# A change to a kernel

A Trainium2 kernel in raw Bass. Each change is traced through the code before it is run; then its result is given, and at the end why.

## The inputs

From the reference program:

~~~python
D_MODEL = 1024
BATCH = 1
SEQ = 2048
DEPTH = 1
DEC_BATCH = 8
DEC_SEQ = 4
PAST_LEN = 2048
PAGE_SIZE = 128
C_CONV = 512
CONV_W = 31
N_HEADS = 8
N_KV_HEADS = 4
HEAD_DIM = 64
Q_PER_KV = N_HEADS // N_KV_HEADS
ATTN_W = N_HEADS * HEAD_DIM
N_IDX_HEADS = 8
IDX_DIM = 64
TOPK_MAX = 256
Q_BLOCK = 128
N_GROUPS = 4
EXP_PER_GROUP = 8
N_EXPERTS = N_GROUPS * EXP_PER_GROUP
EXPERT_TOP_K = 2
D_EXPERT = 256
MOE_BLOCK = 128
DN_ALPHA = (2 * DEPTH) ** 0.25
DN_BETA = (8 * DEPTH) ** -0.25
LN_EPS = 1e-5
SPLIT_SIZES = (C_CONV, C_CONV, N_HEADS * HEAD_DIM, N_KV_HEADS * HEAD_DIM, N_KV_HEADS * HEAD_DIM,
               N_IDX_HEADS * IDX_DIM, IDX_DIM, N_IDX_HEADS, 2 * D_MODEL)
N_IN = sum(SPLIT_SIZES)
SPLIT_POINTS = tuple(np.cumsum(SPLIT_SIZES)[:-1].tolist())
kernel_name = 'hybrid_conformer_dsa_hmoe_step'
~~~

The reference program's inputs, by name, type and shape:

~~~text
x_prompt: float32 [1, 2048, 1024]
x_sample: float32 [8, 4, 1024]
cache_k: float32 [1, 160, 128, 4, 64]
cache_v: float32 [1, 160, 128, 4, 64]
cache_kidx: float32 [1, 160, 128, 64]
state_conv: float32 [1, 8, 30, 512]
page_table: int32 [8, 16]
w_in: float32 [1, 1024, 4680]
b_in: float32 [1, 4680]
conv_w: float32 [1, 31, 512]
conv_b: float32 [1, 512]
conv_ln_g: float32 [1, 512]
conv_ln_b: float32 [1, 512]
w_conv_out: float32 [1, 512, 1024]
w_attn_out: float32 [1, 512, 1024]
w_out: float32 [1, 1024, 1024]
ln1_g: float32 [1, 1024]
ln1_b: float32 [1, 1024]
router_group_w: float32 [1, 1024, 4]
router_group_b: float32 [1, 4]
router_expert_w: float32 [1, 1024, 32]
router_expert_b: float32 [1, 32]
w_gate: float32 [1, 32, 1024, 256]
w_up: float32 [1, 32, 1024, 256]
w_down: float32 [1, 32, 256, 1024]
ln2_g: float32 [1, 1024]
ln2_b: float32 [1, 1024]
~~~

## The kernel

This version passes the check below. Parts that the changes do not touch are left out, as marked.

~~~python
from contextlib import ExitStack
import concourse.bass as bass
from concourse import mybir
F32 = mybir.dt.float32
I32 = mybir.dt.int32
ALU = mybir.AluOpType
ACT = mybir.ActivationFunctionType
AX = mybir.AxisListType
P = 128
D = 1024
KD = D // P
T = 2048
DB, DS = 8, 4
S = DB * DS
TT = T + S
NT = T // P
# ... lines 17 to 25 left out
LN_EPS = 1e-5
ALPHA = 2.0 ** 0.25
# ... lines 28 to 32 left out
        self.eng, self.sem, self.count = eng, sem, 0
    def link(self, ins):
        self.count += 1
        ins.then_inc(self.sem, 1)
        self.eng.wait_ge(self.sem, self.count)
# ... lines 38 to 62 left out
    def sem(self, name):
        self.sems.append(self.nc.alloc_semaphore(self.tag + name))
        return self.sems[-1]
# ... lines 66 to 126 left out
    at = 0
# ... lines 128 to 167 left out
def front(nc, c, arena, early, edges, kT, kiT, later, wi_tok):
# ... lines 169 to 171 left out
    with Phase(nc, "p_") as ph:
# ... lines 173 to 186 left out
        xt = arena[:, 0:9 * D].rearrange("p (i d) -> p i d", d=D)
# ... lines 188 to 225 left out
        both = ph.ps("kvw", [P, 2, 512])
# ... lines 227 to 229 left out
        x_loaded = [ph.sem(f"x_loaded{j}") for j in range(9)]
# ... lines 231 to 238 left out
        ones_made, sum_ready, mean_full, centred, squared, sum2_ready, var_full, var_kept, rstd_ready, diag_ready, rstd_full, scaled, y_done = (
            ph.sem(n) for n in ("ones_made", "sum_ready", "mean_full", "centred", "squared", "sum2_ready", "var_full", "var_kept", "rstd_ready", "diag_ready", "rstd_full", "scaled", "y_done"))
# ... lines 241 to 268 left out
        with ph.block() as block:
            @block.sync
            def _(sp):
# ... lines 272 to 277 left out
                def tokens(half, j):
# ... lines 279 to 282 left out
                    sp.dma_start(xt[0:rows_in(half, j), j, :], src).then_inc(x_loaded[j], 16)
# ... lines 284 to 347 left out
            def _(pool):
# ... lines 349 to 359 left out
                def rstd(q):
# ... lines 361 to 364 left out
                    m.then_inc(rstd_ready, 1)
# ... lines 366 to 369 left out
                for n, half, slot, blk, col, rows, kind in BLOCKS:
# ... lines 371 to 376 left out
                    nc.gpsimd.tensor_tensor(w_lo[:, slot], w[:, slot], w_hi[:, slot].bitcast(F32), ALU.subtract).then_inc(w_split[slot], 1)
# ... lines 378 to 413 left out
            def _(pe):
                def turn(half, j):
                    i = 2 * (8 * half + j)
                    n = rows_in(half, j)
                    pe.wait_ge(x_loaded[j], 16 * (half + 1 if j < 8 else 1))
# ... lines 419 to 459 left out
                def last_rows():
                    pe.wait_ge(u_ready, 1)
                    pe.wait_ge(e_kept, len(STEPS))
                    for b in range(CB):
                        nc.tensor.matmul(kw[0:HIST, b * P:(b + 1) * P], uh[:, b, T // 2:T // 2 + HIST], c.ident[:], start=True, stop=True)
                    for b in range(CB):
                        m = nc.tensor.matmul(kw[S:2 * S, b * P:(b + 1) * P], unew[:, b, :], c.ident[:], start=True, stop=True)
                    m.then_inc(u_turned, 1)
# ... lines 468 to 569 left out
            def _(act):
# ... lines 571 to 577 left out
                def evict(n, tb):
# ... lines 579 to 589 left out
                    nc.scalar.activation(into[0:rows, tb * width:(tb + 1) * width], bank(n, tb)[0:rows, 0:width], func,
                                         bias=c.cols[0:rows, blk:blk + 1]).then_inc(acc_kept, 1)
# ... lines 592 to 624 left out
                def early_count(p):
# ... lines 626 to 640 left out
                    for k, t in enumerate(EARLY_GROUPS[g]):
                        i = EARLY_COL[t]
                        act.wait_ge(e_counted, 3 * p + k + 1)
                        nc.scalar.activation(e_side[:, i:i + 1], e_count[:, r, i:i + 1], ACT.Sign, bias=e_bound[:, i:i + 1], scale=-1.0).then_inc(e_sided, 1)
# ... lines 645 to 663 left out
                def later_narrow(p):
# ... lines 665 to 668 left out
                    nc.scalar.activation(l_side[:, i:i + 1], l_count[:, r, i:i + 1], ACT.Sign, bias=l_bound[:, i:i + 1], scale=-1.0).then_inc(l_sided, 1)
# ... lines 670 to 723 left out
            def _(dve):
                ch = Chain(dve, s_chain)
                def turn(half, j):
                    i, n = 2 * (8 * half + j), rows_in(half, j)
                    for h in range(2):
                        dve.wait_ge(x_hi_done, i + h + 1)
                        at = slice(j * P, j * P + n)
                        nc.vector.tensor_tensor(x_lo[:, 4 * h:4 * h + 4, at], turn_bank[(i + h) % 4].rearrange("p (k t) -> p k t", k=4)[:, :, 0:n],
                                                x_hi[:, 4 * h:4 * h + 4, at].bitcast(F32), ALU.subtract).then_inc(x_kept, 1)
# ... lines 733 to 753 left out
                def convolve(half, b):
# ... lines 755 to 770 left out
                    dve.sem_inc(conv_done, 1)
# ... lines 772 to 796 left out
                def diagonals(q):
                    half, width, y, mem = part(q)
                    dve.wait_ge(rstd_ready, q + 1)
# ... lines 800 to 948 left out
    def __init__(self, ph, n, rows=P):
# ... lines 950 to 967 left out
    ch.link(nc.vector.tensor_scalar(sure, score, high, None, ALU.is_gt, ALU.add, accum_out=need))
# ... lines 969 to 1113 left out
        self.scores, self.dots, self.turns, self.halves = {}, {}, {}, {}
# ... lines 1115 to 1169 left out
def attend_prompt(nc, c, early, edges, kT, kiT, later, wi_tok):
    at = Counts()
    with Phase(nc, "q_") as ph:
# ... lines 1173 to 1229 left out
        with ph.block() as block:
# ... lines 1231 to 1593 left out
            def _(pool):
# ... lines 1595 to 1600 left out
                def narrow(j, r):
# ... lines 1602 to 1605 left out
                    nc.gpsimd.tensor_scalar(mid[:, j % 4, r + 1:r + 2], mid[:, j % 4, r:r + 1], step[:, j % 2:j % 2 + 1], width[:, j % 4, r + 1:r + 2],
                                            ALU.add, ALU.subtract).then_inc(mid_ready[j % 2], 1)
                def bounds(j):
# ... lines 1609 to 1618 left out
                    pool.sem_inc(bound_ready, 1)
# ... lines 1620 to 1630 left out
                def gather(unit):
                    pool.wait_ge(exp_done, 2 * LAST_GATHERS + unit + 1)
                    if unit == 0:
                        pool.wait_ge(relu_used, len(at.halves))
# ... lines 1635 to 1671 left out
    at = [c.late[:, i * D:(i + 1) * D] for i in (0, 1, 2, 3, 4, 6, 7)]
# ... lines 1673 to 1679 left out
        at = c.late[:, 5 * D:6 * D]
# ... lines 1681 to 1704 left out
NTL = NT + 1
# ... lines 1706 to 1754 left out
def prepare(nc, c, mem, y_s, room, branch_weights, first):
    with Phase(nc, "n_") as ph:
# ... lines 1757 to 1766 left out
        part = ph.sb("part", [S, 1], I32)
# ... lines 1768 to 1795 left out
        with ph.block() as block:
# ... lines 1797 to 1840 left out
            def _(pe):
# ... lines 1842 to 1876 left out
                def sums():
                    pe.wait_ge(dots_kept, 5)
                    pe.wait_ge(sel_ready, 2)
                    for g in range(2):
                        for n, (k0, w) in enumerate(CHUNKS[0:4]):
# ... lines 1882 to 1887 left out
                def turn(u):
                    pe.wait_ge(k_loaded[u % KR], 16 * (u // KR + 1))
                    for gh in range(2):
# ... lines 1891 to 1893 left out
                        elif e >= 3:
# ... lines 1895 to 1944 left out
            def _(act):
# ... lines 1946 to 1959 left out
                def keep(u):
# ... lines 1961 to 1964 left out
                    elif u % 4 == 0:
                        act.wait_ge(dots_full, 16 * j + 16)
                    nc.scalar.copy(kT[:, j % 2, u % 4, 1, :], ptk[(2 * u + 1) % 5][:]).then_inc(kept[1], 1)
                def count(r):
                    act.wait_ge(mid_ready, r + 1)
                    nc.scalar.activation(junk, mem.sc[:], ACT.Sign, bias=mem.th.mid[:], scale=-1.0, accum_out=mem.th.count[:]).then_inc(counted, 1)
# ... lines 1971 to 1987 left out
            def _(dve):
# ... lines 1989 to 1996 left out
                def queries():
                    for x in range(2):
                        half = slice(x * HD, (x + 1) * HD)
# ... lines 2000 to 2004 left out
                    dve.sem_inc(q_ready, 1)
# ... lines 2006 to 2017 left out
                def keep(u):
# ... lines 2019 to 2022 left out
                    elif u % 4 == 0:
# ... lines 2024 to 2039 left out
                def bounds():
# ... lines 2041 to 2046 left out
                    dve.sem_inc(mid_ready, 1)
                def narrow(r):
                    dve.wait_ge(counted, r + 1)
                    search_round(ch, nc.vector, mem.th, [(0, 1, SIGNS_LEFT, ALU.is_le)])
                    dve.sem_inc(mid_ready, 1)
# ... lines 2052 to 2081 left out
def mix(nc, c, mem, y_s, room, wc, wa, branch_weights, first, logits, pk):
    NB = T // 512
    items = [ORDER[4 * b:4 * b + 4] if b < LAST_BLOCK else ORDER[4 * b:] for b in range(NB)]
    with Phase(nc, "x2_") as ph:
        wo = room
        sm = ph.sb("sm", [P, LS])
        gain, bias = ph.sb("gain", [P, D]), ph.sb("bias", [P, D])
# ... lines 2089 to 2102 left out
        mT = c.shared[:, 2 * D:2 * D + (KD - NR) * 512].rearrange("p (k t) -> p k t", k=KD - NR)
        xt = c.late[:, 5 * D:6 * D]
        x1 = c.late[:, 6 * D:8 * D].rearrange("p (i d) -> p i d", i=2)
        x1T = c.shared[:, D:2 * D].rearrange("p (k t) -> p k t", k=KD)
        stats, mv, eps = ph.sb("stats", [P, 2, 6]), ph.sb("mv", [P, 2]), ph.sb("eps", [P, 1])
# ... lines 2108 to 2122 left out
        top, negmax, total, part = ph.sb("top", [P, 2, len(CHUNKS)]), ph.sb("negmax", [P, 2]), ph.sb("total", [P, 2]), ph.sb("part", [P, NKV])
        AB = ph.ps("AB", [P, 4, 512])
        pB = [AB[:, 2 + i, :] for i in range(2)]
        pC = ph.ps("C", [P, 2, 512])
        pX, pS = ph.ps("X", [P, 512]), ph.ps("S", [P, 512])
        o_weights, affine, made, x_loaded = (ph.sem(n) for n in ("o_weights", "affine", "made", "x_loaded"))
        x1_stored = [ph.sem(f"x1_stored{i}") for i in range(2)]
        ab_full, m_done, c_full, c_kept, var_ready, rstd_ready, x1_ready, x_full, x_kept, r_full, r_kept, s_chain = (
            ph.sem(n) for n in ("ab_full", "m_done", "c_full", "c_kept", "var_ready", "rstd_ready", "x1_ready", "x_full", "x_kept", "r_full", "r_kept",
                                "chain"))
        sm_loaded, mask_ready, mask_full, mask_used, max_ready, exp_done, p_turned, p_kept, v_used, vnew_loaded, pv_done, so_ready, so_turned, so_kept = (
            ph.sem(n) for n in ("sm_loaded", "mask_ready", "mask_full", "mask_used", "max_ready", "exp_done", "p_turned", "p_kept", "v_used", "vnew_loaded",
                                "pv_done", "so_ready", "so_turned", "so_kept"))
        gs_loaded, gs_turned, gs_kept, sb_full, prod_done, st_full, ms_done = (
            ph.sem(n) for n in ("gs_loaded", "gs_turned", "gs_kept", "sb_full", "prod_done", "st_full", "ms_done"))
        v_loaded = [ph.sem(f"v_loaded{i}") for i in range(2)]
# ... lines 2139 to 2150 stand in the diff
        def step_of(start, n, pos):
            for g in range(2):
                if pos is not None and start[g] <= pos < start[g] + n[g]:
                    return g, pos - start[g]
            return None
# ... lines 2156 to 2162 left out
        with ph.block() as block:
            @block.sync
            def _(sp):
# ... lines 2166 to 2176 left out
                def residual(n):
                    t = ORDER[n]
                    if n:
                        sp.wait_ge(c_kept, n)
                    src = c.xp[t * P:t * P + P, :] if t < NT else c.xs
                    sp.dma_start(xt[0:rows_of(t), :], src).then_inc(x_loaded, 16)
                def store(n):
                    t = ORDER[n]
                    r = rows_of(t)
                    sp.wait_ge(x1_ready, n + 1)
                    sp.dma_start(c.x1[t * P:t * P + r, :], x1[0:r, n % 2, :]).then_inc(x1_stored[n % 2], 16)
# ... lines 2188 to 2191 left out
                for b in range(NB):
                    for f in range(2, KD):
                        if f + GS - 2 < KD:
# ... lines 2195 to 2197 left out
                        if b == 0 and f == 3:
                            sp.dma_start(wo[:], w_out[:, NR:KD]).then_inc(o_weights, 16)
# ... lines 2200 to 2216 left out
                    for m, t in enumerate(items[b]):
# ... lines 2218 to 2234 left out
                sp.wait_ge(x1_stored[0], 16 * (NT // 2 + 1))
                sp.wait_ge(x1_stored[1], 16 * (NT // 2))
            @block.gpsimd
            def _(pool):
# ... lines 2239 to 2275 left out
                for b in range(NB):
                    for f in range(KD):
                        if b == 0 and f == NR:
# ... lines 2279 to 2282 left out
                            pool.dma_start(gain[:], c.inp["ln1_g"].to_broadcast([P, D])).then_inc(affine, 16)
                            pool.dma_start(bias[:], c.inp["ln1_b"].to_broadcast([P, D])).then_inc(affine, 16)
# ... lines 2285 to 2287 left out
                            for q in range(4):
                                rows = slice(q * S, (q + 1) * S)
# ... lines 2290 to 2295 left out
                    for m, t in enumerate(items[b]):
                        r = rows_of(t)
                        sample(place_of(b, m, 0))
                        pool.wait_ge(var_ready, n + 1)
                        nc.gpsimd.tensor_tensor(mv[0:r, 1:2], mv[0:r, 1:2], eps[0:r], ALU.pow).then_inc(rstd_ready, 1)
# ... lines 2301 to 2303 left out
            def _(pe):
                def mask_chunk(g, i):
# ... lines 2306 to 2310 left out
                    if g and i == 0:
                        pe.wait_ge(r_kept, 8)
# ... lines 2313 to 2352 left out
                def turn_gates():
                    pe.wait_ge(gs_loaded, 16)
                    for j in range(4):
                        for q in range(4):
                            m = nc.tensor.matmul(pB[0][32 * q:32 * q + 32, j * P:(j + 1) * P], gs[:, 4 * q + j, :], c.ident[:], start=True, stop=True)
                            if j == 3:
                                m.then_inc(gs_turned, 1)
                def sample_branches():
# ... lines 2361 to 2363 left out
                    for k in range(CB):
                        for q in range(4):
                            x, w = ((y_s[:, k, :], wc), (oT_s[:, k, :], wa))[q // 2]
                            h = q % 2
                            m = nc.tensor.matmul(pB[0][32 * q:32 * q + 32, :], x, w[:, k, h * 512:(h + 1) * 512], start=(k == 0), stop=(k == CB - 1))
                            if k == CB - 1:
                                m.then_inc(sb_full, 1)
                def turn_products():
                    pe.wait_ge(prod_done, 1)
                    for q in range(4):
                        if q:
                            pe.wait_ge(st_full, q)
                        for j in range(4):
                            rows = slice(32 * q, 32 * q + 32)
                            at = 256 * (q // 2) + 32 * (4 * (q % 2) + j)
                            m = nc.tensor.matmul(pB[0][:, at:at + S], prod_s[rows, j * P:(j + 1) * P], c.ident[rows, rows], start=True, stop=True)
# ... lines 2380 to 2398 left out
                def branch(b, f):
# ... lines 2400 to 2406 left out
                    for k in range(CB):
                        m = nc.tensor.matmul(pB[f % 2], wa[:, k, f * P:(f + 1) * P], oT[:, k, :], start=(k == 0), stop=(k == CB - 1))
                    m.then_inc(ab_full, 1)
                def out(n, h, part=slice(0, KD)):
                    t = ORDER[n]
                    r, s = rows_of(t), t % 4
                    if h == 0 and n >= 2 and part.start == 0:
                        pe.wait_ge(c_kept, n - 1)
                    if h == 0 and t == NT and part.start == 0:
                        pe.wait_ge(ms_done, 2)
                    at, half = slice(s * P, s * P + r), slice(h * 512, (h + 1) * 512)
                    for k in range(NR)[part]:
                        hi, lo = (mT_hi[:, k, at], mT_lo[:, k, at]) if t < NT else (ms_hi[:, k], ms_lo[:, k])
                        nc.tensor.matmul(sums_of(n)[0:r, h, :], hi, wo_hi[:, k, half], start=(k == 0), stop=False)
                        nc.tensor.matmul(sums_of(n)[0:r, h, :], hi, wo_lo[:, k, half], start=False, stop=False)
                        nc.tensor.matmul(sums_of(n)[0:r, h, :], lo, wo_hi[:, k, half], start=False, stop=False)
                    for k in range(max(NR, part.start), part.stop):
                        x = mT[:, k - NR, at] if t < NT else mT_s[:, k, :]
# ... lines 2425 to 2433 stand in the diff
                        if n == 8:
                            pe.wait_ge(mask_used, 7)
                    else:
                        pe.wait_ge(x_kept, 2 * n + (1 if turned_into(n, 1) is pX else 0))
                    for k in range(4):
                        m = nc.tensor.transpose(turned_into(n, h)[:, k * P:k * P + r], x1[0:r, n % 2, (4 * h + k) * P:(4 * h + k + 1) * P], c.ident[0:r, 0:r])
                    m.then_inc(x_full, 1)
                def route(n):
                    r = rows_of(ORDER[n])
# ... lines 2443 to 2448 stand in the diff
                def join(n):
                    r = rows_of(ORDER[n])
                    if n == 0:
                        pe.wait_ge(halves_made, 4)
                    pe.wait_ge(halves_kept, 2 * n + 2)
                    nc.tensor.matmul(pX[0:r, P:P + NL], halves_T[:, 0:r], pick_halves, start=True, stop=True).then_inc(r_full, 1)
                pe.wait_ge(c.wa_loaded, 16 * CB)
                n = 0
                for b in range(NB):
                    for f in range(KD):
                        branch(b, f)
                        if b and f == 0:
                            route(n - 2)
# ... lines 2462 to 2475 left out
                    for m, t in enumerate(items[b]):
                        out(n, 0, slice(0, NR))
                        if m == 0:
                            out(n, 1, slice(0, NR))
# ... lines 2480 to 2484 left out
                        out(n, 0, slice(NR, KD))
# ... lines 2486 to 2488 left out
                        out(n, 1, slice(NR if m == 0 else 0, KD))
# ... lines 2490 to 2501 left out
            def _(act):
                def sample(pos):
                    for r in rounds_at(pos):
                        if r:
                            act.wait_ge(mid_ready, r)
                        nc.scalar.activation(sure, mem.sc[:], ACT.Sign, bias=mem.th.mid[:], scale=-1.0, accum_out=mem.th.count[:]).then_inc(counted, 1)
                    if step_of(EXP_AT, (1, 1), pos):
                        g = step_of(EXP_AT, (1, 1), pos)[0]
                        act.wait_ge(max_ready, g + 1)
                        nc.scalar.activation(sm[:], sm[:], ACT.Exp, bias=negmax[:, g:g + 1], scale=SM_SCALE, accum_out=total[:, g:g + 1]).then_inc(exp_done, 1)
# ... lines 2512 to 2520 left out
                    if step_of(OT_AT, (1, 1), pos):
                        g = step_of(OT_AT, (1, 1), pos)[0]
                        act.wait_ge(so_turned, 2 * g + 2)
                        for x in range(2):
                            half = slice(x * HD, (x + 1) * HD)
                            src = pS[half, 0:P].rearrange("d (b k x q) -> d x k b q", b=4, k=CB, x=2)[:, x]
                            nc.scalar.copy(oT_s[half, :, 16 * g:16 * g + 16].rearrange("d k (b q) -> d k b q", b=4), src).then_inc(so_kept, 1)
                    if pos == GATES_AT:
                        act.wait_ge(gs_turned, 4)
                        nc.scalar.copy(gates_s, pB[0]).then_inc(gs_kept, 1)
# ... lines 2531 to 2537 left out
                def keep(n, h):
                    r = rows_of(ORDER[n])
                    act.wait_ge(x_full, 2 * n + h + 1)
# ... lines 2541 to 2553 left out
                for b in range(NB):
                    for f in range(KD):
# ... lines 2556 to 2569 left out
                    for m, t in enumerate(items[b]):
# ... lines 2571 to 2583 left out
            def _(dve):
# ... lines 2585 to 2587 left out
                def end_search():
# ... lines 2589 to 2591 left out
                    dve.sem_inc(edges_ready, 1)
                def tally():
# ... lines 2594 to 2596 left out
                    ch.link(nc.vector.scalar_tensor_tensor(part_edge, part_sc, part_edges[:, 0:1], part_sure, ALU.is_ge, ALU.subtract))
                    ch.link(nc.vector.tensor_tensor_scan(part_run, part_edge, part_edge, 0.0, ALU.add, ALU.max))
                    dve.sem_inc(tallied, 1)
                def choose():
# ... lines 2601 to 2605 left out
                    dve.sem_inc(parts_masked, 1)
                def mask_chunk(g, i):
# ... lines 2608 to 2613 left out
                    dve.sem_inc(mask_used, 1)
                    if i == 4:
                        nc.vector.tensor_scalar(negmax[:, g:g + 1], top[:, g, i:i + 1], -SM_SCALE, None, ALU.mult).then_inc(max_ready, 1)
                def normalise(g):
# ... lines 2618 to 2626 left out
                    dve.sem_inc(so_ready, 1)
                def sample(pos):
                    for r in rounds_at(pos):
                        dve.wait_ge(counted, r + 1)
                        search_round(ch, nc.vector, th, [(0, 1, SIGNS_LEFT, ALU.is_le)])
                        dve.sem_inc(mid_ready, 1)
# ... lines 2633 to 2642 left out
                    if pos == SBRANCH_AT:
                        dve.wait_ge(gs_kept, 1)
                        dve.wait_ge(sb_full, 4)
                        nc.vector.tensor_tensor(prod_s, pB[0], gates_s, ALU.mult).then_inc(prod_done, 1)
                def split_weights(k):
                    dve.wait_ge(wo_hi_done, k + 1)
                    nc.vector.tensor_tensor(wo_lo[:, k], wo_raw[:, k], wo_hi[:, k].bitcast(F32), ALU.subtract).then_inc(wo_split, 1)
                for k in range(NR):
                    split_weights(k)
                def split(b, f):
                    dve.wait_ge(m_hi_done, NR * b + f + 1)
                    nc.vector.tensor_tensor(mT_lo[:, f], raw[:, f % 2], mT_hi[:, f].bitcast(F32), ALU.subtract).then_inc(m_split, 1)
                def logit(n):
                    t = ORDER[n]
# ... lines 2657 to 2662 stand in the diff
                        i = 8 * b + f
                        dve.wait_ge(g_loaded[i % GS], 48 * (i // GS + 1))
                        ch.mark(nc.vector.tensor_tensor(t1[:], conv_b[i % GS], gates[i % GS][:, 0, :], ALU.mult))
                        if 1 <= f <= NR:
                            split(b, f - 1)
                        dve.wait_ge(ab_full, i + 1)
                        if f == 0 and b:
                            dve.wait_ge(c_full, 4 * b)
# ... lines 2671 to 2673 left out
                        ch.link(nc.vector.tensor_tensor(dst, pB[f % 2], gates[i % GS][:, 1, :], ALU.mult))
# ... lines 2675 to 2677 left out
                        if b and f == 5:
                            logit(n - 1)
                            dve.wait_ge(made, 2)
                            dve.wait_ge(r_kept, n)
# ... lines 2682 to 2684 left out
                        dve.wait_ge(m_done, i + 1)
                    for m, t in enumerate(items[b]):
                        r = rows_of(t)
                        if m >= 2:
                            logit(n - 2)
                        if m == 4:
# ... lines 2691 to 2696 stand in the diff
                        if n >= 2:
                            dve.wait_ge(x1_stored[n % 2], 16 * (n // 2))
                            dve.wait_ge(x_full, 2 * (n - 1))
                        z, o = xt[0:r, :], x1[0:r, n % 2, :]
                        ch.link(nc.vector.scalar_tensor_tensor(o, z, ALPHA, sums_of(n)[0:r].rearrange("p h n -> p (h n)"), ALU.mult, ALU.add))
                        dve.sem_inc(c_kept, 1)
                        for h in range(2):
                            ch.mark(nc.vector.bn_stats(stats[0:r, h, :], o[:, h * 512:(h + 1) * 512]))
                        ch.sync()
                        ch.link(nc.vector.bn_aggr(mv[0:r, :], stats[0:r].rearrange("p h s -> p (h s)")))
                        nc.vector.tensor_scalar(mv[0:r, 1:2], mv[0:r, 1:2], LN_EPS, None, ALU.add).then_inc(var_ready, 1)
                        sample(place_of(b, m, 1))
                        if STURN_AT == place_of(b, m, 1):
                            dve.wait_ge(st_full, 4)
                            ch.link(nc.vector.tensor_copy(mT_s.rearrange("p k t -> p (k t)"), pB[0][:, 0:256]))
                            nc.vector.tensor_tensor(mT_s.rearrange("p k t -> p (k t)"), mT_s.rearrange("p k t -> p (k t)"), pB[0][:, 256:512], ALU.add).then_inc(ms_done, 1)
                            dve.wait_ge(ms_done, 1)
                            ch.link(nc.vector.tensor_copy(ms_hi[:], mT_s[:, 0:NR]))
                            nc.vector.tensor_tensor(ms_lo[:], mT_s[:, 0:NR], ms_hi[:].bitcast(F32), ALU.subtract).then_inc(ms_done, 1)
                        dve.wait_ge(rstd_ready, n + 1)
                        ch.link(nc.vector.tensor_scalar(o, o, mv[0:r, 0:1], mv[0:r, 1:2], ALU.subtract, ALU.mult))
                        if n == 0:
                            dve.wait_ge(affine, 64)
                        ch.link(nc.vector.tensor_tensor(o, o, gain[0:r, :], ALU.mult))
                        ch.link(nc.vector.tensor_tensor(o, o, bias[0:r, :], ALU.add))
                        dve.sem_inc(x1_ready, 1)
                        n += 1
                logit(n - 2)
                dve.wait_ge(r_kept, n - 1)
                for stage in range(3):
                    pick(ch, nc, logits, pk, wk, NT, NTL, stage)
# ... lines 2728 to 2734 left out
class Picks:
    def __init__(self, ph):
        self.oh = ph.sb("oh", [P, 2, NTL, NE], mybir.dt.bfloat16)
        self.tops = ph.sb("tops", [P, 2, NTL, 1])
        self.ex = ph.sb("ex", [P, NTL, NG])
# ... lines 2740 to 2744 left out
def pick(ch, nc, logits, pk, wk, a, b, stage):
# ... lines 2746 to 2748 left out
    if stage == 0:
        ch.link(nc.vector.tensor_reduce(top, lg, AX.X, ALU.max))
        ch.mark(nc.vector.tensor_tensor(pk.ex[:, a:b], lg, top.to_broadcast([P, n, NG]), ALU.subtract))
        first_of(ch, nc, goh, lg, top, pk.order[:, :, 0:NG], t1, (P, n, NG))
        ch.link(nc.vector.tensor_scalar(goh, goh, -1.0, BIG, ALU.add, ALU.mult))
        for g in range(NG):
            part = slice(g * EPG, (g + 1) * EPG)
# ... lines 2756 to 2770 left out
class Weights:
    def __init__(self, ph):
        self.gu = ph.sb("wgu", [P, WS, 2, KD, F])
# ... lines 2774 to 2777 left out
        self.x_loaded = [ph.sem(f"x_loaded{i}") for i in range(2)]
# ... lines 2779 to 2788 left out
def gather_first_rows(pool, c, w, first_tok):
    pool.indirect_dma_start(w.rows[:, 0, :], None, c.x1, bass.IndirectOffsetOnAxis(ap=first_tok[:, 0:1], axis=0)).then_inc(w.x_loaded[0], 16)
def gather_quarters(pool, c, w, slot_quarter, j):
    quarters = c.x1.rearrange("t (r d) -> (t r) d", r=CT)
    for x in range(CT):
        pool.indirect_dma_start(w.rows[:, j % 2, x * QD:(x + 1) * QD], None, quarters,
                                bass.IndirectOffsetOnAxis(ap=slot_quarter[:, x, j:j + 1], axis=0)).then_inc(w.x_loaded[j % 2], 16)
def load_residual(q, c, last, t):
    n = min(P, TT - t * P)
    q.dma_start(last.z[t][0:n, :], c.x1[t * P:t * P + n, :]).then_inc(last.loaded[t], 16)
def load_gate_up(q, c, w, e, slot):
    for g, name in enumerate(("w_gate", "w_up")):
        src = c.inp[name][0].rearrange("e (p k) f -> p e (k f)", k=KD)
# ... lines 2802 to 2805 left out
def route(nc, c, logits, pk, gate, place, slots, tables, last, w):
    expert_of, groups_before = tables
    first_tok, slot_quarter = slots
    BF16 = mybir.dt.bfloat16
    with Phase(nc, "r_") as ph:
        wk = PickWork(ph, 1)
        both = ph.sb("both", [P, NTL, NE], BF16)
        gsum = ph.sb("gsum", [P, NTL, 1])
        ratio, ratio1 = ph.sb("ratio", [P, NTL, 1]), ph.sb("ratio1", [P, NTL, 1])
        ones, below = ph.sb("ones", [P, P], BF16), ph.sb("below", [P, P], BF16)
        spare = c.shared[:, 3 * NTL * NE:]
# ... lines 2817 to 2819 left out
        rank = c.shared[:, 2 * NTL * NE:3 * NTL * NE].rearrange("p (t e) -> p t e", t=NTL)
        el = c.shared[:, 0:2 * NTL * NE].rearrange("p (a t e) -> p a t e", a=2, t=NTL)
# ... lines 2822 to 2824 left out
        placef = spare[:, 2 * P:2 * P + 2 * NTL].rearrange("p (a t) -> p a t", a=2)
        cut = ph.sb("cut", [P, 2, 2, NTL], I32)
        cutf = spare[:, 3 * P:3 * P + 4 * NTL].rearrange("p (a x t o) -> p a x t o", a=2, x=2, o=1)
        count = spare[:, P:2 * P].rearrange("p (o n) -> p o n", o=1)
        token = ph.sb("token", [P, NTL, 1])
        row = ph.sb("row_of", [P, 2, NTL, P], F32R)
        col = ph.sb("col_of", [P, NTL, COLS], F32R)
# ... lines 2832 to 2838 left out
        tiles_made, slots_kept, quarters_full, quarters_known = (ph.sem(n) for n in ("tiles_made", "slots_kept", "quarters_full", "quarters_known"))
        parts = ((0, NTL // 2), (NTL // 2, NTL))
        with ph.block() as block:
# ... lines 2842 to 2846 left out
            def _(pool):
# ... lines 2848 to 2851 left out
                nc.gpsimd.iota(token[:], [[P, NTL], [0, 1]], base=-MIDDLE, channel_multiplier=1, allow_small_or_imprecise_dtypes=True).then_inc(made, 1)
# ... lines 2853 to 2856 left out
                for x in range(CT):
                    one = c.ident[:, x * HB:(x + 1) * HB].rearrange("p (r s) -> p r s", r=1)
                    nc.gpsimd.tensor_copy(pick_tile[:, x], one.to_broadcast([P, CT, HB])).then_inc(tiles_made, 1)
                    pool.wait_ge(tiles_made, 2 * x + 1)
                    nc.gpsimd.memset(quarter_of[x * HB:(x + 1) * HB], float(CT * MIDDLE + x)).then_inc(tiles_made, 1)
# ... lines 2862 to 2869 stand in the diff
                    load_down(act, c, w, e, e)
                act.wait_ge(e_ready, 1)
                nc.scalar.activation(pk.ex[:], pk.ex[:], ACT.Exp).then_inc(e_done, 1)
                nc.scalar.activation(ratio[:], ratio[:], ACT.Exp).then_inc(e_done, 1)
            @block.tensor
            def _(pe):
# ... lines 2876 to 2890 left out
                for a in range(2):
                    for h, (t0, t1) in enumerate(parts):
                        pe.wait_ge(places_ready, 2 * a + h + 1)
                        for t in range(t0, t1):
                            n = min(P, TT - t * P)
                            m = nc.tensor.matmul(pslot[:, 0:COLS], row[0:n, a, t, :], col[0:n, t, :], start=(a == 0 and t == 0), stop=(a == 1 and t == NTL - 1))
# ... lines 2897 to 2903 left out
            def _(dve):
# ... lines 2905 to 2910 left out
                dve.sem_inc(m_ready, 1)
                ch.link(nc.vector.tensor_tensor(ratio[:], pk.tops[:, 1], pk.tops[:, 0], ALU.subtract))
                dve.sem_inc(e_ready, 1)
# ... lines 2914 to 2929 left out
                ch.link(nc.vector.tensor_tensor(start, end, nblk, ALU.subtract))
# ... lines 2931 to 2937 left out
                ch.link(nc.vector.tensor_tensor(rank[:, NT], rank[:, NT], last_sum[:, 0:NE], ALU.subtract))
# ... lines 2939 to 2947 left out
                for a in range(2):
                    for t0, t1 in parts:
# ... lines 2950 to 2955 left out
                        dve.sem_inc(places_ready, 1)
# ... lines 2957 to 2967 left out
                nc.vector.tensor_scalar(slot_quarter[:].rearrange("p x j -> p (x j)"), pquarter[:, 0:CT * NBLK], float(CT), quarter_of,
                                        ALU.mult, ALU.add).then_inc(quarters_known, 1)
def experts(nc, c, slot_quarter, tables, place, last, w):
    expert_of, groups_before = tables
    with Phase(nc, "e_") as ph:
        xg = w.rows
        xT = ph.sb("xT", [P, KD, P])
# ... lines 2975 to 2978 left out
        wide = 2 * KD * F
        hT = [c.shared[:, wide:wide + P], c.early[:, 4 * D:4 * D + P]]
        gu_of = [None] + [m.rearrange("p (g k f) -> p g k f", g=2, k=KD) for m in (c.shared[:, 0:wide], c.late[:, 0:wide], c.late[:, wide:2 * wide])]
# ... lines 2982 to 2990 left out
        CH = KD // 2
        rounds = (NBLK - 3) // 2
        def tile_of(x):
            return slice(x * HB, (x + 1) * HB)
        def part(k):
            return slice(k * P, (k + 1) * P)
        with ph.block() as block:
            @block.sync
            def _(sp):
# ... lines 3000 to 3008 left out
                for j in range(SURE, NBLK):
                    sp.dma_start(c.yb[j * P:j * P + P, :], c.x1[0:P, :]).then_inc(w.y_filled, 16)
# ... lines 3011 to 3019 left out
                sp.wait_ge(x_kept, NBLK + 1)
                sp.dma_start(w.rows[:, 0, :], c.inp["ln2_g"].to_broadcast([P, D])).then_inc(w.affine_loaded, 16)
                sp.dma_start(w.rows[:, 1, :], c.inp["ln2_b"].to_broadcast([P, D])).then_inc(w.affine_loaded, 16)
                sp.wait_ge(gu_full, CT * NBLK + CT)
                for t in range(2 * LAG, NEXT):
# ... lines 3025 to 3030 stand in the diff
                live = pool.value_load(groups_before[0:1, NE - 1:NE], min_val=1, max_val=NBLK)
                done = [pool.value_load(groups_before[0:1, NE - WS + slot:NE - WS + slot + 1], min_val=1, max_val=NBLK) for slot in range(WS - 1)]
                pool.wait_ge(w.y_stored[0], (live + 1) // 2 * 16 + 16)
                pool.wait_ge(w.y_stored[1], live // 2 * 16 + 16)
                pool.sem_inc(seen_pool, 1)
                for t in range(YEARLY):
                    if t % 2 == 0:
                        pool.wait_ge(gu_full, done[t // 2] * CT + CT)
                        pool.sem_inc(seen_pool, 1)
                    gather_pair(pool, c, w, place, t)
            @block.tensor
            def _(pe):
                pe.sem_inc(gu_full, CT)
                pe.sem_inc(y_full, 2 * CT)
                def turn_first():
                    pe.wait_ge(w.x_loaded[0], 16)
                    for h in range(2):
                        for k in range(4):
                            m = nc.tensor.transpose(pX[h][:, part(k)], xg[:, 0, 4 * h + k:D:KD], c.ident[:])
                        m.then_inc(x_turned, 1)
                def up(slot, j, e):
                    pe.wait_ge(x_kept, j + 2)
                    pe.wait_ge(h_done, 2 * j + 2)
                    pe.sem_inc(seen, 1)
                    for k in range(KD):
                        if k == 0:
                            pe.wait_ge(gu_landed, j + 1)
                        for x in range(CT):
# ... lines 3059 to 3061 left out
                            m = nc.tensor.matmul(pG[slot][tile_of(x), :].rearrange("p (g f) -> p g f", g=2), xT[:, k, tile_of(x)], weights,
                                                 start=(k == 0), stop=(k == KD - 1))
                            if k == KD - 1:
# ... lines 3065 to 3069 left out
                def down(j, e):
# ... lines 3071 to 3073 left out
                    for k in range(2):
                        pe.wait_ge(h_kept, 2 * j + (k + 3))
                        for h in range(2):
                            if k == 0 and h == 0:
                                pe.wait_ge(y_kept, j + 1)
                            pe.sem_inc(seen, 1)
                            for x in range(CT):
                                cols = slice(h * 512, (h + 1) * 512)
# ... lines 3082 to 3104 left out
            def _(act):
                act.sem_inc(y_kept, 1)
                for b in range(2):
                    act.sem_inc(w.y_stored[b], 16)
                for slot in range(WS):
                    act.sem_inc(w.gu_loaded[slot], 32)
                for slot in range(WD):
                    act.sem_inc(w.d_loaded[slot], 16)
# ... lines 3113 to 3118 left out
                def copy_gate_up(e):
# ... lines 3120 to 3122 left out
                    act.sem_inc(gu_landed, 1)
# ... lines 3124 to 3126 left out
                def copy_down(e):
# ... lines 3128 to 3130 left out
                    act.sem_inc(d_landed, 1)
# ... lines 3132 to 3172 left out
            def _(dve):
                dve.sem_inc(h_done, 4)
                dve.sem_inc(h_kept, 2)
# ... lines 3176 to 3196 left out
                def turn(slot, landed, j):
                    dve.wait_ge(gu_full, CT * j + CT)
                    dve.wait_ge(w.x_loaded[slot], landed)
                    nc.vector.transpose(xT[:].rearrange("p k (x s) -> p k x s", x=CT),
                                        xg[:, slot, :].rearrange("p (x f k) -> p k x f", x=CT, k=KD)).then_inc(x_kept, 1)
# ... lines 3202 to 3231 left out
def combine(nc, c, gate, place, last, w):
    rows = [min(P, TT - t * P) for t in range(NTL)]
    H = D // 2
    with Phase(nc, "o_") as ph:
        squares = ph.sb("squares", [P, D], mybir.dt.bfloat16)
        diag = ph.sb("diag", [P, ZS, 2, P])
        total, mean, var, eps = ph.sb("total", [P, NTL]), ph.sb("mean", [P, NTL]), ph.sb("var", [P, NTL]), ph.sb("eps", [P, 1])
        pZ = [ph.ps(f"Z{i}", [P, 2, H]) for i in range(ZS)]
        made, diag_made, z_full, summed, mean_ready, var_ready, var_padded, rstd_ready, centred, scaled, biased, z_stored = (
            ph.sem(n) for n in ("made", "diag_made", "z_full", "summed", "mean_ready", "var_ready", "var_padded", "rstd_ready", "centred", "scaled", "biased",
# ... lines 3242 to 3244 left out
        gain, bias = w.rows[:, 0, :], w.rows[:, 1, :]
        with ph.block() as block:
            @block.sync
            def _(sp):
                for t, n in enumerate(rows):
                    if t + NEXT < NTL:
# ... lines 3251 to 3254 left out
                sp.wait_ge(z_stored, 16 * NTL)
# ... lines 3256 to 3258 left out
            def _(pe):
                for t, n in enumerate(rows):
# ... lines 3261 to 3264 left out
                    for h in range(2):
                        at = slice(h * H, (h + 1) * H)
# ... lines 3267 to 3270 left out
            def _(act):
# ... lines 3272 to 3277 left out
                def square(t):
                    n = rows[t]
                    act.wait_ge(mean_ready, t + 1)
                    if t:
                        act.wait_ge(var_ready, t)
                    nc.scalar.activation(squares[0:n, :], z(t)[0:n, :], ACT.Square, bias=mean[0:n, t:t + 1], accum_out=var[0:n, t:t + 1]).then_inc(var_ready, 1)
                def scale(t):
                    n = rows[t]
                    act.wait_ge(centred, t + 1)
                    act.wait_ge(rstd_ready, t + 1)
# ... lines 3288 to 3298 left out
            def _(pool):
# ... lines 3300 to 3303 left out
                for t, n in enumerate(rows):
                    pool.wait_ge(var_ready, t + 1)
                    v = var[0:n, t:t + 1]
                    nc.gpsimd.tensor_scalar(v, v, 1.0 / D, LN_EPS, ALU.mult, ALU.add).then_inc(var_padded, 1)
                    pool.wait_ge(var_padded, t + 1)
                    nc.gpsimd.tensor_tensor(v, v, eps[0:n], ALU.pow).then_inc(rstd_ready, 1)
# ... lines 3310 to 3314 left out
            def _(dve):
# ... lines 3316 to 3323 left out
                def centre(t):
                    n = rows[t]
                    dve.wait_ge(mean_ready, t + 1)
                    dve.wait_ge(var_ready, t + 1)
                    nc.vector.scalar_tensor_tensor(z(t)[0:n, :], z(t)[0:n, :], mean[0:n, t:t + 1], gain[0:n, :], ALU.add, ALU.mult).then_inc(centred, 1)
                def add_bias(t):
                    n = rows[t]
                    dve.wait_ge(scaled, t + 1)
                    nc.vector.tensor_tensor(z(t)[0:n, :], z(t)[0:n, :], bias[0:n, :], ALU.add).then_inc(biased, 1)
# ... lines 3333 to 3350 left out
def build(nc, inp, out, upto=99, skip=()):
# ... lines 3352 to 3357 left out
    c.x1 = nc.dram_tensor("x1", (TT, D), F32).ap()
# ... lines 3359 to 3362 left out
    with Phase(nc, "g_") as g:
# ... lines 3364 to 3383 left out
        with Phase(nc, "b_") as ph:
# ... lines 3385 to 3400 left out
            with Phase(nc, "l_") as ph3:
# ... lines 3402 to 3404 left out
                last.loaded = [ph3.sem(f"loaded{t}") for t in range(NTL)]
# ... lines 3406 to 3429 left out
~~~

## The check

Each version is built for the chip and then run in the instruction-level simulator with its race detector on. The run must end, and the outputs must be finite and agree with the reference within bounds. A version can fail by a data race, a semaphore race, a deadlock, NaN or inf, wrong values, a read of memory that it has not written, or a refusal by the build. The simulator fills memory that was never written with NaN and refuses most reads of bytes that still belong to an earlier tile.

## Change 1, to the kernel above

~~~diff
--- before.py
+++ after.py
@@ -2139,12 +2139,15 @@
         mid_ready, counted = ph.sem("mid_ready"), ph.sem("counted")
         parts_loaded, edges_ready, edges_loaded, tables_made, tallied, tally_full, parts_masked = (
             ph.sem(n) for n in ("parts_loaded", "edges_ready", "edges_loaded", "tables_made", "tallied", "tally_full", "parts_masked"))
+        last_half_full, last_half_ready = ph.sem("last_half_full"), ph.sem("last_half_ready")
         wo_hi_done, wo_split, m_hi_done, m_split = (ph.sem(n) for n in ("wo_hi_done", "wo_split", "m_hi_done", "m_split"))
         halves_made, halves_full, halves_kept = (ph.sem(n) for n in ("halves_made", "halves_full", "halves_kept"))
         half_rows = [slice(a * (P // 2), a * (P // 2) + NL) for a in range(2)]
         def sums_of(n):
             return pC if n % 2 else AB[:, 0:2, :]
         def turned_into(n, h):
+            if n == NTL - 1:
+                return pB[h]
             return pB[1] if h and n % 4 != 3 and n < NT else pX
         def mask_bank(g, i):
             return pS if g == 0 else pX if i < 2 else pB[0]
@@ -2425,9 +2428,13 @@
                         m = nc.tensor.matmul(sums_of(n)[0:r, h, :], x, wo[:, k - NR, half], start=False, stop=(k == KD - 1))
                     if h and part.stop == KD:
                         m.then_inc(c_full, 1)
+                    elif n == NTL - 1 and part.stop == KD:
+                        m.then_inc(last_half_full, 1)
                 def turn(n, h):
                     r = rows_of(ORDER[n])
-                    if h == 0:
+                    if n == NTL - 1:
+                        pe.wait_ge(last_half_ready, h + 1)
+                    elif h == 0:
                         pe.wait_ge(x1_ready, n + 1)
                         if n:
                             pe.wait_ge(r_kept, n)
@@ -2443,6 +2450,8 @@
                     if n == 0:
                         pe.wait_ge(first.r_weights, 32)
                     pe.wait_ge(x_kept, 2 * n + 2)
+                    if n == NTL - 1:
+                        pe.wait_ge(r_kept, n)
                     for k in range(KD):
                         m = nc.tensor.matmul(pX[half_rows[k % 2], 0:r], wr[:, k, :], x1T[:, k, 0:r], start=(k < 2), stop=(k >= KD - 2))
                     m.then_inc(halves_full, 1)
@@ -2657,6 +2666,29 @@
                     r = rows_of(t)
                     dve.wait_ge(r_full, n + 1)
                     nc.vector.tensor_tensor(logits[0:r, t, :], pX[0:r, P:P + NL], rb[0:r], ALU.add).then_inc(r_kept, 1)
+                def last_rows(n):
+                    dve.wait_ge(x_loaded, 16 * (n + 1))
+                    dve.wait_ge(x1_stored[n % 2], 16 * (n // 2))
+                    dve.wait_ge(x_full, 2 * (n - 1))
+                    halves = [slice(h * 512, (h + 1) * 512) for h in range(2)]
+                    z, o = xt, x1[:, n % 2, :]
+                    for h, at in enumerate(halves):
+                        if h:
+                            dve.wait_ge(c_full, n + 1)
+                        else:
+                            dve.wait_ge(last_half_full, 1)
+                        ch.link(nc.vector.scalar_tensor_tensor(o[:, at], z[:, at], ALPHA, sums_of(n)[:, h, :], ALU.mult, ALU.add))
+                        ch.link(nc.vector.bn_stats(stats[:, h, :], o[:, at]))
+                    dve.sem_inc(c_kept, 1)
+                    ch.link(nc.vector.bn_aggr(mv[:], stats[:].rearrange("p h s -> p (h s)")))
+                    nc.vector.tensor_scalar(mv[:, 1:2], mv[:, 1:2], LN_EPS, None, ALU.add).then_inc(var_ready, 1)
+                    dve.wait_ge(rstd_ready, n + 1)
+                    for at in halves:
+                        ch.link(nc.vector.tensor_scalar(o[:, at], o[:, at], mv[:, 0:1], mv[:, 1:2], ALU.subtract, ALU.mult))
+                        ch.link(nc.vector.tensor_tensor(o[:, at], o[:, at], gain[:, at], ALU.mult))
+                        ch.link(nc.vector.tensor_tensor(o[:, at], o[:, at], bias[:, at], ALU.add))
+                        dve.sem_inc(last_half_ready, 1)
+                    dve.sem_inc(x1_ready, 1)
                 n = 0
                 for b in range(NB):
                     for f in range(KD):
@@ -2691,6 +2723,10 @@
                             dve.wait_ge(r_kept, n - 1)
                             for stage in range(3):
                                 pick(ch, nc, logits, pk, wk, 4 * LAST_BLOCK, NT - 1, stage)
+                        if n == NTL - 1:
+                            last_rows(n)
+                            n += 1
+                            continue
                         sample(place_of(b, m, 0))
                         dve.wait_ge(c_full, n + 1)
                         dve.wait_ge(x_loaded, 16 * (n + 1))
@@ -2862,8 +2898,6 @@
                     pool.wait_ge(tiles_made, 2 * x + 2)
                 pool.wait_ge(slots_known, 1)
                 gather_first_rows(pool, c, w, first_tok)
-                pool.wait_ge(quarters_known, 1)
-                gather_quarters(pool, c, w, slot_quarter, 1)
             @block.scalar
             def _(act):
                 for e in range(FIRST):
@@ -3025,6 +3059,7 @@
                     load_residual(sp, c, last, t)
             @block.gpsimd
             def _(pool):
+                gather_quarters(pool, c, w, slot_quarter, 1)
                 for j in range(2, NBLK):
                     pool.wait_ge(x_kept, j)
                     gather_quarters(pool, c, w, slot_quarter, j)
~~~

### Trace

1. Hunks in order.
 - Two new semaphores, `last_half_full` and `last_half_ready`.
 - `turned_into(n, h)` returns `pB[h]` (banks 2 and 3 of `AB`) for n = 16; before it gave `pX`.
 - `out`: the last matmul of h = 0, part ending at KD, n = 16, increments `last_half_full`.
 - `turn`: n = 16 waits `last_half_ready >= h + 1` in place of `x1_ready`, `r_kept` and `x_kept`.
 - `route`: n = 16 also waits `r_kept >= 16` before writing `pX`.
 - DVE `last_rows(n)`: touches `xt`, `x1[:, 0]`, `stats`, `mv`, `c_kept`, `var_ready`, `x1_ready`; the loop calls it and then `continue`s.
 - Routing phase: Pool loses `wait_ge(quarters_known, 1)` and `gather_quarters(..., 1)`.
 - Expert phase: Pool begins with that gather, into `w.rows[:, 1]`, raising `w.x_loaded[1]`.

2. Which tile is n = 16, and has it 128 rows? `ORDER` is left out. At m = 4 the DVE waits `r_kept >= n - 1 = 15` and picks columns `4 * LAST_BLOCK` to `NT - 1`, so tile 14 is among n = 0..14 and tile 15 is not needed. After the loop `logit(n - 2) = logit(15)` is followed by `pick(..., NT, NTL, ...)`, so the 32-row tile is n = 15. Then n = 16 is tile 15 with 128 rows. The unsliced `xt`, `x1[:, n % 2, :]`, `mv[:]` therefore name only rows that `residual(16)` and the matmuls write.

3. `last_half_full`. For n = 16, m = 4, so the PE runs `out(16, 0, slice(0, NR))`, then `out(16, 0, slice(NR, KD))`, then `out(16, 1, slice(0, KD))`. The first has stop NR and does not increment. The second does, once. The third takes `if h` and brings `c_full` to 17. The DVE waits 1, then 17. The final increment sits on a matmul, and the Trainium skill's tensor engine page says matmuls complete in program order, so bank 0 is complete at the first wait.

4. Does the DVE reading half 0 collide with the PE writing half 1? `sums_of(16)` is `AB[:, 0:2, :]`: h = 0 is bank 0, h = 1 is bank 1, 2 KiB each. The Trainium skill's PSUM page makes the collision unit bank × quadrant, so different banks are free. Reuse of both banks is covered by `pe.wait_ge(c_kept, n - 1)` = 15, reached after n = 14 was read.

5. Could the early wait stall the PE before `out(16, 1)`? The PE's interposed calls are left out. If they include turns of n = 15, those want `x1_ready >= 16`, `r_kept >= 15` and `x_kept >= 31`. The DVE gave `x1_ready` 16 in the n = 15 trip and `r_kept` 15 in `logit(14)`, both before `last_rows`. `last_rows` adds only the wait for the first half; `x_full >= 30` the old body had too. Nothing in half 0 gates an increment that the old schedule gave earlier. Closed.

6. The buffers of `last_rows`. `x_loaded >= 272` is 17 loads; `x1_stored[0] >= 128` is the eight even stores n = 0..14; `x_full >= 30` means the turns through n = 14 have read `x1[:, 0]`. Each sum is linked before its `bn_stats`, each `bn_stats` before `bn_aggr`, and `bn_aggr` before the `mv[:, 1:2]` add. The previous Pool use of `mv` ended at `rstd_ready` 16, waited for in the n = 15 trip. Pool waits `var_ready >= 17` and gives `rstd_ready` 17, which the DVE awaits before scaling. `gain` and `bias` were awaited at n = 0. Splitting elementwise work by columns changes no value, and the statistics still cover both halves.

7. `c_kept` reaches 17 once, as before, and `residual(16)` needed only 16. `x1_ready` reaches 17 after both halves, so `store(16)` reads finished rows. `n += 1` before `continue` leaves n = 17 for `logit(15)` after the loop.

8. Skipped DVE work: `sample(place_of(3, 4, 0))`, its sibling for 1, and the `STURN_AT` block. Could another engine wait for one? The place constants are left out. But `out` for tile NT, n = 15, waits `ms_done >= 2`, and the DVE awaits `c_full` 16 before leaving n = 15. `ms_done` comes after `st_full` 4, which follows `prod_done`, `sb_full` and the whole sample chain of search, mask, softmax and products. That chain therefore ended on the DVE before the n = 16 trip. No printed sample step falls outside it.

9. `turn(16, h)` into `pB[h]` drops the `x_kept` and `r_kept` waits. Earlier readers of `pB[0]`: the DVE's branch products, masks, sample product and `mT_s` copy, all before `last_half_ready` in DVE order with linked completion; ACT's `gates_s` copy, covered by the DVE's `gs_kept` wait. Earlier readers of `pB[1]`: the DVE's branch products, covered in the same way, and ACT's keeps, the last of them the keep of (14, 1), since 14 % 4 = 2. That is count 30 of `x_kept`. The DVE ran `logit(14)`, which needs `r_full` 15, `join(14)` and `route(14)`, and the latter waited `x_kept >= 30`. So the read is finished. `turn(16, 0)` reads columns 0:512 after value 1 while the DVE writes 512:1024; the bytes are disjoint.

10. `x1T`: ACT's keep of (16, 0) overwrites what `route(15)` reads. The old `turn(16, 0)` waited `r_kept >= 16`, which needs `join(15)`; in a passing kernel `route(15)` and `join(15)` must precede that turn on the PE, or it would never run. The diff keeps that order, matmuls complete in order, and keep waits `x_full >= 33`. Ordered. By the same argument ACT's copy of the halves of n = 15 precedes its keep of n = 16.

11. `pX`: `logit(15)` may now read columns P onward while the PE moves on. The turns go to other banks, and `route(16)` waits `r_kept >= 16` before writing. ACT's reads there ended by `x_kept` 34 and, through `join(15)`, `halves_kept` 32. Does that wait form a cycle? The DVE reaches `logit(15)` after `last_rows` and needs `r_full` 16 from `join(15)`, which precedes `turn(16, 0)`. No cycle. `join(16)` follows on the PE, so its columns are safe as well.

12. ACT's `keep` body past `x_full` is left out. It has to read `turned_into(n, h)`, whose result already varied between `pX` and `pB[1]` by n. The printed lines show no fixed bank.

13. The moved gather. The writer of `slot_quarter` is the last DVE instruction in routing, with `quarters_known`. The reader is now Pool's first instruction in the experts' block. No printed wait joins them, so the order rests on the end of `ph.block()` and of `Phase`, which are left out. The blocks follow one another for every engine, and phases free SBUF, PSUM and semaphores at their ends. That suggests an ordering boundary but does not display it. This stays the one open risk.

14. Counts after the move: `w.x_loaded[1]` gets the same CT increments of 16, issued before j = 3 on the same slot. The DVE turn for j = 1 waits that value; Pool's j = 1 gather waits for nothing, so no cycle. `w.rows` belongs to `w`, alive in both phases, and `c.x1` was fully stored at the end of `mix`.

15. Weighing: the last-tile split closes on banks, counts and order. The riskiest new PSUM access is `turn(16, 1)` into `pB[1]`, closed by `route(14)`'s `pe.wait_ge(x_kept, 2 * n + 2)` through `logit(14)`. The remaining doubt is the phase boundary replacing `quarters_known`; a failure there would be a race. The forecast is a pass.

Verdict before the run: it passes the check (chance of passing: 80 in 100).

### Result

The version passed the check. It also gave the right result on a Trainium2 chip.

## Why change 1 passed

A near version failed with a data race:

~~~text
PsumBankConflict: PSUM bank conflict (core 0): PE WRITE(x2_ps_X) and the earlier DVE READ(x2_ps_X) both use PSUM bank 6, partitions 0-31, and nothing orders them: the earlier instruction is DVE instruction #2143 and engine PE is only synchronized with DVE instructions through #2142.
Prior Instruction I-22656 : DVE TensorTensor wait:S[x2_r_full]>=16 out=[dt.float32@b_logits_set+576:[[612, 32], [1, 36]]] in=[dt.float32@x2_ps_X_set+128:[[512, 32], [1, 36]], dt.float32@x2_rb_set:[[36, 32], [1, 36]]] op=AluOpType.add  update:S[x2_r_kept]++1
[cut]
~~~

From that version to this one:

~~~diff
--- before.py
+++ after.py
@@ -2451,4 +2451,6 @@
                         pe.wait_ge(first.r_weights, 32)
                     pe.wait_ge(x_kept, 2 * n + 2)
+                    if n == NTL - 1:
+                        pe.wait_ge(r_kept, n)
                     for k in range(KD):
                         m = nc.tensor.matmul(pX[half_rows[k % 2], 0:r], wr[:, k, :], x1T[:, k, 0:r], start=(k < 2), stop=(k >= KD - 2))
@@ -2459,6 +2461,4 @@
                         pe.wait_ge(halves_made, 4)
                     pe.wait_ge(halves_kept, 2 * n + 2)
-                    if n == NTL - 1:
-                        pe.wait_ge(r_kept, n)
                     nc.tensor.matmul(pX[0:r, P:P + NL], halves_T[:, 0:r], pick_halves, start=True, stop=True).then_inc(r_full, 1)
                 pe.wait_ge(c.wa_loaded, 16 * CB)
~~~

The weakest place is bank `pX` at the last tile. Before the change, `turn(16, 0)` waited for `r_kept >= 16`, so `logit(15)` had finished reading `pX[0:r, P:P + NL]` before the PE wrote there again. Now the turns of n = 16 go to `pB[h]` and wait only for `last_half_ready`, so that protection is gone. On the DVE, `logit(15)` comes after all of `last_rows(16)`, so no `last_half_ready` value covers it. `route(16)` is the first later PE writer of `pX`. Its new `pe.wait_ge(r_kept, n)` stands before the matmuls and holds them until count 16, which `logit(15)` gives.

The near version had that wait in `join(16)`, after the matmuls of `route(16)` had already written the bank. Its message names a PE write to `x2_ps_X` and the DVE add that waits `x2_r_full >= 16`, reads 32 partitions of 36 columns at offset 128, and raises `r_kept`: that is `logit(15)`. That the write is one of `route(16)`'s matmuls follows from the moved wait.

The deciding rule is the PSUM page's, and the message applies it: two engines on one bank and quadrant need an order, even at different columns. The near version on a chip: not run.

The trace in hindsight. The forecast was right. Step 11 decided it: it follows the dropped `r_kept` wait to `logit(15)`, puts `route(16)`'s wait for 16 before the write, and shows no cycle, since `join(15)` precedes `turn(16, 0)`. The near message agrees with step 2: the n = 15 tile has 32 rows, and 576 is 16 times 36.

Step 15 names `turn(16, 1)` into `pB[1]` as riskiest, while the near run shows the fault at `pX`, closed in step 11.

Steps 5, 8 and 12 rest partly on left-out lines, as does step 13's phase boundary. The pass settles the doubt about that boundary under the checker, and the chip result was right too.

To carry over. When a PE write is redirected to another PSUM bank and its waits are dropped, find the next PE write to the old bank and check that a wait before it still covers the last DVE read there, even at other columns.
